# Two-group attention with output projection, then product-key routed experts

A Trainium2 kernel in raw Bass, and a series of changes to it. Each change is traced through the code, then its result is given.

The kernel works on nine tiles of 128 rows, eight prompt tiles and one sample tile. For each tile the sync queue loads `xT`, the gpsimd engine's `gain` multiplies it in place, and the tensor engine's `project` builds five column blocks in PSUM. The scalar engine's `piece` copies each block out with the scale `rstd[:, 0:1]`, which a scalar-engine root and the vector engine's `invert_rms` produce. Scores, exponentials and transposes of one tile are interleaved with the next tile's projections, and a second part gathers expert rows into a ring of ten slots by indirect DMA. Every engine runs its own instruction stream, and only semaphore counts order reads and writes between them.

## The inputs

The reference program's inputs, by name, type and shape:

~~~text
x_prompt: float32 [1, 1024, 1024]
x_sample: float32 [8, 16, 1024]
cache_a_k: float32 [1, 8, 256, 8, 64]
cache_a_v: float32 [1, 8, 256, 8, 64]
cache_b_k: float32 [1, 8, 128, 2, 64]
cache_b_v: float32 [1, 8, 128, 2, 64]
norm1_g: float32 [1, 1024]
w_in: float32 [1, 1024, 2304]
rel_bias: float32 [1, 8, 320]
sinks: float32 [1, 8]
out_norm_a_g: float32 [1, 512]
out_norm_b_g: float32 [1, 512]
w_out: float32 [1, 1024, 1024]
norm2_g: float32 [1, 1024]
w_query: float32 [1, 1024, 2048]
sub_keys: float32 [1, 8, 2, 128, 128]
expert_u: float32 [1, 16384, 1024]
expert_v: float32 [1, 16384, 1024]
norm_f_g: float32 [1024]
~~~

## The kernel

This version passes the check below. Parts that the changes do not touch are left out, as marked.

~~~python
import concourse.bass as bass
from concourse import mybir
from concourse.alu_op_type import AluOpType as ALU
from contextlib import ExitStack
F32 = mybir.dt.float32
U32 = mybir.dt.uint32
BF16 = mybir.dt.bfloat16
ACT = mybir.ActivationFunctionType
AX_X = mybir.AxisListType.X
P = 128
D = 1024
KD = D // P
HD = 64
H = 8
AW = H * HD
NT_PROMPT = 8
NT = 9
W_IN = 3 * AW + AW + 4 * HD
A_BLK = 5
A_KEYS = A_BLK * P
B_KEYS = 2 * P
STREAMS = 8
FR = 16
CA = 256
CB = 128
EPS = 1e-6
SCALE = HD ** -0.5
NEG = -1e30
LOWEST = -3.0e38
NKEYS = 128
TOPK = 16
ROWS = [TOPK // (i + 1) for i in range(TOPK)]
CAND = sum(ROWS)
SLOTS = H * TOPK
RING = 10
FIRST_BLOCK = 4
QSP = 2
FOURS = SLOTS // 4
COLLECT_AT, SQUARES_AT, FINISH_AT = 0, 4, 5
STEP_LENGTH = {"halves": 4, "sums": 6, "best": 3, "experts": 6}
SELECTION = []
# ... lines 42 to 64 left out
PE_AT, ACT_AT, DVE_AT = {}, {}, {}
# ... lines 66 to 72 left out
PE_EARLY = {30: [("x2T",)], 31: [("q", 0, 0)]}
ACT_EARLY = {29: [("norm",)], 31: [("x2T",)]}
DVE_EARLY = {29: [("norm",)]}
FIRST_SHARE = (20, 26, 26, 10, 10, 10, 10, 48)
FIRST_LEAD = (0, 6, 6, 6, 6, 6, 6, 0)
FIRST_AT = {b: ([], []) for b in range(8)}
# ... lines 79 to 84 left out
ARENA = 56000
V_RING, VB_RING = 6, 3
Z_IN = 3 * AW + P
BLOCKS = (0, 1, 3, 4, 2)
PIECES = range(5)
FILL = ((2, 4), (2, 4), (4, 2), (2, 4), (2, 2), (2, 2), (2, 2), (2, 2))
FILL_SAMPLE = ((2, 6), (2, 6), (2, 6), (2, 6), (2, 6), (0, 0), (0, 0), (0, 0))
def fill(t, m, behind):
    counts = FILL if t + 1 < NT_PROMPT else FILL_SAMPLE
    first = sum(sum(c) for c in counts[:m]) + (counts[m][0] if behind else 0)
    return [(i // KD, i % KD) for i in range(first, first + counts[m][behind])]
def ends(t, m, behind):
    return [k for k, j in fill(t, m, behind) if j == KD - 1]
OUT_ORDER = ((1, 0, 2), (1, 1, 3), (0, 0, 6), (0, 1, 7))
OUT_ORDER_SAMPLE = ((1, 0, 0), (1, 1, 1), (0, 0, 6), (0, 1, 7))
S_A, S_B = slice(0, CA + FR), slice(CA + 2 * FR, CA + 3 * FR + CB)
S_KEYS = S_B.stop
class Chain:
    def __init__(self, eng, sem):
        self.eng, self.sem, self.n = eng, sem, 0
    def restart(self):
        self.settle()
        self.eng.sem_clear(self.sem)
        self.n = 0
    def mark(self, ins):
        ins.then_inc(self.sem, 1)
        self.n += 1
    def pass_on(self):
        self.eng.sem_inc(self.sem, 1)
        self.n += 1
        self.settle()
    def settle(self):
        self.eng.wait_ge(self.sem, self.n)
# ... lines 118 to 130 left out
def build(nc, ins, outs):
# ... lines 132 to 134 left out
    h_dram = nc.dram_tensor("h_scratch", (NT * P, D), F32, kind="Internal").ap()
    ctx = ExitStack()
    with ctx:
        def sem(name):
            return ctx.enter_context(nc.semaphore(name))
        PS = ctx.enter_context(nc.psum_tensor("PS", [P, 8, 512], F32))
        ident_t = ctx.enter_context(nc.sbuf_tensor("ident", [P, P], F32))
        ident = ident_t[:, :]
        eps = ctx.enter_context(nc.sbuf_tensor("eps", [P, 1], F32))[:, :]
        arena_t = ctx.enter_context(nc.sbuf_tensor("arena", [P, ARENA], F32))
# ... lines 145 to 148 left out
        def carve(*shape):
            n = 1
            for s in shape:
                n *= s
            v = arena_t[:, top[0]:top[0] + n]
            top[0] += n
            assert top[0] <= ARENA, top[0]
            if len(shape) == 2:
                v = v.rearrange("p (a b) -> p a b", a=shape[0])
            return v
# ... lines 159 to 162 left out
        RING_AT = shared_top
# ... lines 164 to 179 left out
        STATE_AT = top[0]
# ... lines 181 to 204 left out
        EARLY_AT = top[0]
        v_0, vb_0, vb_1 = carve(AW), carve(P), carve(P)
        top[0] += 3
        ROWS_AT = top[0]
# ... lines 209 to 216 left out
        PT, OA, OB, OB_SAMPLE, SSQ, UNIT = 4, 6, 2, 7, 5, 7
        Q_FIRST, K_FIRST = 2, 3
# ... lines 219 to 231 left out
        proj_psum = sem("proj_psum")
        z_ready = sem("z_ready")
        kv_stored = sem("kv_stored")
        qkT_psum = sem("qkT_psum")
# ... lines 236 to 267 left out
        drcp_ready = sem("drcp_ready")
        dp_ready = sem("dp_ready")
        dpT_psum = sem("dpT_psum")
        dpT_ready = sem("dpT_ready")
        do_psum = sem("do_psum")
        def a_blocks(t):
            return min(t + 1, A_BLK)
        def b_blocks(t):
            return min(t + 1, 2)
        def has_own(t, m):
            return m < 4 and a_blocks(t) == A_BLK
        def owns(pair):
            return sum(has_own(q // 8, q % 8) for q in range(pair + 1))
        def width(t, m):
            return P * (a_blocks(t) if m < 4 else b_blocks(t))
        def out_place(t, i):
            return (OUT_ORDER if t < NT_PROMPT else OUT_ORDER_SAMPLE)[i]
        def flat(bank):
            return PS[:, bank:bank + 2, :].rearrange("p a b -> p (a b)")
        uv = [arena_t[:, RING_AT + 2 * D * ((r + FIRST_BLOCK) % RING):][:, 0:2 * D] for r in range(RING)]
        assert STATE_AT == RING_AT + 2 * D * RING
        def carve_parts():
            return [carve(D // 2).bitcast(BF16) for _ in range(3)]
        top[0] = STATE_AT
        hb_1, hb_2 = carve(D), carve(D)
        parts_1 = carve_parts()
        top[0] += D // 2
        gf_bc = carve(D)
        expert_T1 = carve(SLOTS).bitcast(U32)
        gate_T1 = carve(SLOTS)
        a_dot = [carve(4) for _ in range(2)]
# ... lines 299 to 335 left out
        ACC, Q_BANK, K_BANK = 0, 6, 7
# ... lines 337 to 371 left out
        def xb(n):
            b = 2 + 2 * (n % 2)
            return PS[:, b:b + 2, :].rearrange("p a b -> p (a b)")
        with nc.Block() as block:
            @block.sync
            def _(sp):
                def load_turned(t):
                    if t:
                        sp.wait_ge(proj_psum, 5 * t)
                    sp.dma_start(xT.rearrange("p a b -> p (a b)"), xT_in[t * P:(t + 1) * P, :]).then_inc(xT_loaded, 16)
                w_v = w_in.rearrange("(k p) n -> p k n", p=P)
                sp.dma_start(g1_sb, g1).then_inc(g1_in, 16)
                load_turned(0)
                for c in BLOCKS:
                    cols = slice(512 * c, min(512 * c + 512, W_IN))
                    for half in range(2):
                        ks = slice(4 * half, 4 * half + 4)
                        sp.dma_start(w_in_sb[:, ks, cols], w_v[:, ks, cols]).then_inc(w_in_in[c][half], 16)
                    if c == BLOCKS[0]:
                        sp.dma_start(x_sb[0], x_prompt[0:P, :]).then_inc(x_in[0], 16)
                load_turned(1)
                sp.dma_start(x_sb[1], x_prompt[P:2 * P, :]).then_inc(x_in[1], 16)
                sp.dma_start(x_sb[2], x_prompt[2 * P:3 * P, :]).then_inc(x_in[2], 16)
                sp.dma_start(g_ab_sb, g_ab).then_inc(const_in, 16)
                sp.dma_start(sink_sb[:, 0:H], sinks[0:1, :].broadcast_to([P, H])).then_inc(const_in, 16)
                sp.dma_start(sink_sb[:, H:H + 2], sink_rows).then_inc(const_in, 16)
                sp.dma_start(bias_a_sb, bias_a).then_inc(const_in, 16)
                sp.dma_start(bias_b_sb, bias_b).then_inc(const_in, 16)
                sp.dma_start(w_out_sb, w_out.rearrange("(k p) n -> p k n", p=P)).then_inc(w_out_in, 16)
                def store_kv(t):
                    sp.wait_ge(z_ready, 5 * t + 5)
                    sample = t == NT_PROMPT
                    rows = slice(0, P) if sample else slice((t - 4) * P, (t - 3) * P)
                    sp.dma_start((ak_s if sample else ak_p)[rows, :], z[:, AW:2 * AW]).then_inc(kv_stored, 16)
                    sp.dma_start((av_s if sample else av_p)[rows, :], v_ring[t % V_RING]).then_inc(kv_stored, 16)
                    if t >= NT_PROMPT - 1:
                        sp.dma_start(bk_s if sample else bk_p, z[:, 3 * AW:Z_IN]).then_inc(kv_stored, 16)
                        sp.dma_start(bv_s if sample else bv_p, vb_ring[t % VB_RING]).then_inc(kv_stored, 16)
                def store_h(t):
                    sp.wait_ge(h_ready, 4 * t + 4)
                    sp.dma_start(h_dram[t * P:(t + 1) * P, :], x_sb[t % 3]).then_inc(h_stored, 16)
                    sp.wait_ge(h_stored, 16 * t + 16)
                def load_keys(b):
                    q = cache_k_in[b % 2]
                    sp.dma_start(ckT_sb[b % 2].rearrange("p a b -> p (a b)"), ckT[b * P:(b + 1) * P, :]).then_inc(q, 16)
                    sp.dma_start(ckbT_sb[b % 2], ckbT[b * P:(b + 1) * P, :]).then_inc(q, 16)
                def load_cached_values(b):
                    q = cache_v_in[b % 2]
                    sp.dma_start(cv_sb[b % 2], cv[b * CA:(b + 1) * CA, :].rearrange("(a p) c -> p a c", p=P)).then_inc(q, 16)
                    sp.dma_start(cvb_sb[b % 2], cvb[b * P:(b + 1) * P, :]).then_inc(q, 16)
                def load_new_values(b):
                    q, fr = cache_v_in[b % 2], slice(b * FR, (b + 1) * FR)
                    sp.dma_start(vnew_sb[b % 2][0:FR, :], av_s[fr, :]).then_inc(q, 16)
                    sp.dma_start(vnew_sb[b % 2][32:32 + FR, 0:P], bv_s[fr, :]).then_inc(q, 16)
                def store(t):
                    sp.wait_ge(y_ready, t + 1)
                    sp.dma_start(y_p[t * P:(t + 1) * P, :] if t < NT_PROMPT else y_s, hb[t % 3]).then_inc(y_stored, 16)
                for t in range(NT_PROMPT):
                    if t >= 4:
                        store_kv(t)
                    if t >= 1:
                        store_h(t - 1)
                        if t + 2 < NT:
                            rows = x_prompt[(t + 2) * P:(t + 3) * P, :] if t + 2 < NT_PROMPT else x_sample
                            sp.dma_start(x_sb[(t + 2) % 3], rows).then_inc(x_in[(t + 2) % 3], 16)
                    if t + 2 < NT:
                        load_turned(t + 2)
                sp.dma_start(hb[0], h_dram[0:P, :]).then_inc(h_in[0], 16)
                def load_query_weights(k):
                    cols = slice(512 * k, 512 * k + 512)
                    sp.dma_start(w_query_sb[:, :, cols], w_query.rearrange("(k p) n -> p k n", p=P)[:, :, cols])\
                      .then_inc(w_query_in[k], 16)
# ... lines 444 to 483 left out
            def _(pool):
                ch = Chain(pool, pool_chain)
                ch.mark(pool.memset(ident, 0.0))
                ch.settle()
                pool.memset(eps, EPS).then_inc(ident_ready, 1)
                pool.wait_ge(ident_ready, 1)
                pool.affine_select(out=ident, in_=ident, compare_op=ALU.not_equal, fill=1.0, base=0,
                                   pattern=[[-1, P]], channel_multiplier=1).then_inc(ident_ready, 1)
                pool.wait_ge(ident_ready, 2)
                def gain(t):
                    if t == 0:
                        pool.wait_ge(g1_in, 16)
                    pool.wait_ge(xT_loaded, 16 * (t + 1))
                    pool.tensor_tensor(xT, xT, g1_sb.unsqueeze(2).broadcast_to([P, KD, P]), ALU.mult).then_inc(xT_ready, 1)
                gain(0)
                pool.memset(ones, 1.0).then_inc(masks, 1)
                pool.wait_ge(masks, 1)
                pool.memset(qT[:, KD * P:KD * P + FR], 0.0).then_inc(masks, 1)
                pool.wait_ge(masks, 2)
                pool.wait_ge(const_in, 16 * 5)
                pool.memset(bias_a_sb[0:64, :, A_KEYS - 64:A_KEYS], NEG).then_inc(masks, 1)
                pool.wait_ge(masks, 3)
                pool.memset(bias_a_sb[64:P, :, 0:64], NEG).then_inc(masks, 1)
                pool.wait_ge(masks, 4)
                for t in range(1, NT):
                    gain(t)
                pool.wait_ge(kv_stored, 16 * 14)
                pool.wait_ge(wo_psum, 4 * NT_PROMPT)
                pool.iota(rank, pattern=[[1, CAND]], base=0, channel_multiplier=0,
                          allow_small_or_imprecise_dtypes=True).then_inc(rank_ready, 1)
                pool.wait_ge(rank_ready, 1)
                ch.mark(pool.memset(pick, 0.0))
                ch.settle()
                for i, z in enumerate(wz):
                    pool.memset(z, 0.0).then_inc(zeros_ready, 1)
                    pool.wait_ge(zeros_ready, i + 1)
                pool.affine_select(out=pick, in_=pick, compare_op=ALU.not_equal, fill=1.0, base=0,
                                   pattern=[[-1, P]], channel_multiplier=1).then_inc(pick_ready, 1)
                pool.wait_ge(pick_ready, 1)
                for t in range(NT):
                    pool.wait_ge(routed, t + 1)
                    for o in range(SLOTS):
                        n = t * SLOTS + o
                        tok = 32 * (o % 4) + o // 4
                        r = n % RING
                        if n == 0:
                            pool.wait_ge(do_psum, STREAMS)
                            pool.wait_ge(ssq_psum, NT)
                        if n == RING - FIRST_BLOCK:
                            pool.wait_ge(wo_psum, 4 * NT)
                        if n >= RING and (n - RING) % 4 == 0:
                            pool.wait_ge(four_used, (n - RING) // 4 + 1)
                        pool.indirect_dma_start(
                            out=uv[r], out_offset=None, in_=experts,
                            in_offset=bass.IndirectOffsetOnAxis(ap=expert_T[t % 2][:, tok:tok + 1], axis=0))\
                            .then_inc(uv_in[r], 16)
            @block.scalar
            def _(act):
                def norm(t):
                    act.wait_ge(x_in[t % 3], 16 * (t // 3) + 16)
                    if t >= 2:
                        act.wait_ge(ssq_psum, t - 1)
                    act.activation(xn_flat, x_sb[t % 3], ACT.Square, accum_out=ss[:, 0:1]).then_inc(ss_ready, 1)
                    act.wait_ge(ss_ready, t + 1)
                    act.activation(rstd[:, 0:1], ss[:, 0:1], ACT.Sqrt, bias=eps, scale=1.0 / D).then_inc(rms_ready, 1)
                def piece(t, k):
                    c, scale = BLOCKS[k], rstd[:, 0:1]
                    act.wait_ge(proj_psum, 5 * t + k + 1)
                    if k == 0:
                        act.wait_ge(rstd_ready, t + 1)
                    if c == 1 and t >= 5:
                        act.wait_ge(kv_stored, 32 * (t - 4) if t < NT_PROMPT else 16 * 10)
                    if c in (2, 4) and t >= 2:
                        act.wait_ge(o_psum, 8 * (t - 1))
                    if c == 2:
                        act.activation(v_ring[t % V_RING], PS[:, UNIT, :], ACT.Copy, scale=scale).then_inc(z_ready, 1)
                    elif c == 4:
                        act.activation(vb_ring[t % VB_RING], PS[:, UNIT, P:2 * P], ACT.Copy, scale=scale)
                        act.activation(z[:, 3 * AW:Z_IN], PS[:, UNIT, 0:P], ACT.Copy, scale=scale).then_inc(z_ready, 1)
                    else:
                        at = {0: 0, 1: AW, 3: 2 * AW}[c]
                        act.activation(z[:, at:at + AW], PS[:, UNIT, :], ACT.Copy, scale=scale).then_inc(z_ready, 1)
                def queries(t):
                    for i, (bank, half) in enumerate(((0, 0), (PT, 1))):
                        act.wait_ge(qkT_psum, 4 * t + 2 * i + 1)
                        act.mul(qT[:, 4 * P * half:4 * P * (half + 1)], PS[:, bank, :], SCALE).then_inc(qT_ready, 1)
                def exps(t, m):
                    w = width(t, m)
                    for h in range(2):
                        c = 2 * m + h
                        act.wait_ge(nm_ready, 8 * t + m + 1)
                        act.activation(sc[2 * (m % 2) + h][:, 0:w], sc[2 * (m % 2) + h][:, 0:w], ACT.Exp,
                                       bias=nm[:, c:c + 1], accum_out=den[:, c:c + 1]).then_inc(e_ready, 1)
                    if m >= 4:
                        act.wait_ge(sd_ready, 4 * t + m - 3)
                        act.activation(es[:, 2 * m - 8:2 * m - 6], sd[:, 2 * m - 8:2 * m - 6], ACT.Exp).then_inc(es_ready, 1)
                def evacuate(t, m):
                    w = min(width(t, m), 4 * P)
                    for h in range(2):
                        act.wait_ge(pT_psum, 16 * t + 2 * m + h + 1)
                        act.wait_ge(o_psum, 8 * t + m)
                        act.copy(pT[:, h, 0:w // P, :].rearrange("p a b -> p (a b)"), PS[:, PT + h, 0:w]).then_inc(pT_ready, 1)
                def evacuate_own(t, m):
                    act.wait_ge(own_psum, owns(8 * t + m))
                    act.copy(pT[:, :, A_BLK - 1, :], PS[:, PT, 0:2 * P].rearrange("p (a b) -> p a b", a=2))\
                       .then_inc(own_ready, 1)
                def output(t, g, bank):
                    if t < NT_PROMPT:
                        act.wait_ge(o_psum, 8 * t + 4 + 4 * g)
# ... lines 593 to 596 left out
                    half = slice(4 * g, 4 * g + 4)
                    act.copy(oT[:, half, :].rearrange("p a b -> p (a b)"), PS[:, bank, :]).then_inc(oT_ready, 1)
                    act.wait_ge(oT_ready, 2 * t + g + 1)
                    squares_of = xn if t < NT_PROMPT else sq_s
                    act.activation(squares_of[:, half, :], oT[:, half, :], ACT.Square).then_inc(sq_ready, 1)
                def out_rms(t):
                    act.wait_ge(sso_ready, t + 1)
                    act.activation(rstd[:, 1:3], ss[:, 1:3], ACT.Sqrt, bias=eps, scale=1.0 / AW).then_inc(rmso_ready, 1)
                def stream(b):
                    for r in range(2):
# ... lines 607 to 615 left out
                def stream_turned(b):
                    for r in range(2):
                        act.wait_ge(dpT_psum, 2 * b + r + 1)
                        if b:
                            act.wait_ge(do_psum, b)
                        act.copy(pT[:, r, 0:3, :].rearrange("p a b -> p (a b)"), PS[:, PT + r, 0:3 * P]).then_inc(dpT_ready, 1)
                        act.copy(pT[0:48, r, 3, :], PS[0:48, PT + r, 3 * P:4 * P]).then_inc(dpT_ready, 1)
                def stream_normalise(b):
                    q = b % 2
                    act.wait_ge(drcp_ready, b + 1)
                    for r in range(2):
                        for g, cols in enumerate((S_A, S_B)):
                            w, c = sc_s[2 * q + r][:, cols], 4 * q + 2 * g + r
                            act.activation(w, w, ACT.Copy, scale=rcp[:, c:c + 1]).then_inc(dp_ready, 1)
                def route(t, step, k=0):
                    p = t % 2
                    queries_in, keys_in = (Q_FIRST, K_FIRST) if t == 0 else (Q_BANK, K_BANK)
                    if step == "norm":
                        act.wait_ge(h_in[t % 3], 16 * (t // 3) + 16)
                        act.activation(x2 if t else x2T_flat, hb[t % 3], ACT.Square, accum_out=ss2[:, 0:1]).then_inc(ss2_ready, 1)
                        act.wait_ge(ss2_ready, t + 1)
                        act.activation(rstd2[:, 0:1], ss2[:, 0:1], ACT.Sqrt, bias=eps, scale=1.0 / D)\
                           .then_inc(rms2_ready, 1)
                    if step == "x2T":
# ... lines 640 to 644 left out
                    if step == "keys":
                        act.wait_ge(key_psum, 4 * t + k + 1)
                        if t == 0 and k == 0:
                            act.wait_ge(h_stored, 16 * NT_PROMPT)
                        if 4 * t + k >= 2:
                            act.wait_ge(halves_done, 4 * t + k - 1)
                        at = 4 * (k % 2)
                        act.copy(s_sb[:, at:at + 4, :].rearrange("p a b -> p (a b)"), PS[:, keys_in, :])\
                           .then_inc(key_ready, 1)
                    if step == "gates":
# ... lines 655 to 657 left out
                        act.wait_ge(turn_psum, 2 * t + 2)
                        act.copy(gate_T[p], PS[:, keys_in, 0:P]).then_inc(gate_T_ready, 1)
                        act.wait_ge(gate_T_ready, t + 1)
                def squares(t):
                    act.wait_ge(acc_free, t + 1)
                    act.wait_ge(split_ready, 3 * min(t + 3, NT))
                    act.wait_ge(x2T_psum, min(t + 3, NT))
                    act.activation(x2, hb[t % 3], ACT.Square, accum_out=ss2[:, 1:2]).then_inc(ssf_ready, 1)
                    act.wait_ge(ssf_ready, t + 1)
                    act.activation(rstd2[:, 1:2], ss2[:, 1:2], ACT.Sqrt, bias=eps, scale=1.0 / D)\
                       .then_inc(rmsf_ready, 1)
                act.wait_ge(ident_ready, 2)
                norm(0)
                for k in PIECES:
                    piece(0, k)
                queries(0)
                norm(1)
                for t in range(NT_PROMPT):
                    exps(t, 0)
                    for m in range(8):
                        if m < 7:
                            exps(t, m + 1)
                        if m == 4:
                            output(t, 0, OA)
                        for k in ends(t, m, 0):
                            piece(t + 1, k)
                        evacuate(t, m)
                        for k in ends(t, m, 1):
                            piece(t + 1, k)
                        if has_own(t, m):
                            evacuate_own(t, m)
                    output(t, 1, OB)
                    queries(t + 1)
                    if t + 1 == NT_PROMPT:
                        route(0, "norm")
                    out_rms(t)
                    if t + 2 < NT:
                        norm(t + 2)
                route(0, "x2T")
                stream(0)
                stream_normalise(0)
                route(0, "q", 0)
                for b in range(STREAMS):
# ... lines 701 to 707 left out
                    if b < 3:
                        route(0, "q", b + 1)
                output(NT_PROMPT, 0, OA)
                output(NT_PROMPT, 1, OB_SAMPLE)
                route(0, "gates")
# ... lines 713 to 715 left out
                for t in range(NT):
                    for f in range(FOURS):
# ... lines 718 to 731 left out
                        for g in range(4):
                            tok = 32 * g + f
                            act.activation(wz[n % 2][:, g, 31:32], a_gelu[n % 2][:, g:g + 1], ACT.Copy,
                                           scale=gate_T[t % 2][:, tok:tok + 1]).then_inc(wgt_ready, 1)
                squares(NT - 1)
            @block.vector
            def _(dve):
                ch = Chain(dve, dve_chain)
                def norm(t):
                    dve.wait_ge(rms_ready, t + 1)
                    if t:
                        dve.wait_ge(z_ready, 5 * t)
                    invert_rms(dve, ch, rstd[:, 0:1], ss[:, 0:1], newton[:, :, 0:1], D)
                    dve.sem_inc(rstd_ready, 1)
                def keys(t):
                    slot = slice(t * P, (t + 1) * P)
                    k_to = k_all[:, :, slot] if t < NT_PROMPT else k_new
                    dve.wait_ge(qkT_psum, 4 * t + 2)
                    dve.tensor_copy(k_to, PS[:, 1, :].rearrange("p (a b) -> p a b", a=4)).then_inc(kT_ready, 1)
                    dve.wait_ge(qkT_psum, 4 * t + 4)
                    dve.tensor_copy(kb_all[:, slot] if t < NT_PROMPT else kb_new, PS[:, SSQ, 0:P]).then_inc(kT_ready, 1)
                def out_rms(t):
                    dve.wait_ge(ssq_psum, t + 1)
                    dve.tensor_copy(ss[:, 1:3], PS[:, SSQ, 2 * P:2 * P + 2]).then_inc(sso_ready, 1)
                    dve.wait_ge(rmso_ready, t + 1)
                    invert_rms(dve, ch, rstd[:, 1:3], ss[:, 1:3], newton, AW)
                def residual(t, i):
                    group, half, bank = out_place(t, i)
                    cols = slice(512 * half, 512 * half + 512)
                    dve.wait_ge(wo_psum, 4 * t + i + 1)
                    if i >= 2:
                        dve.wait_ge(h_ready, 4 * t + 2)
                    dve.scalar_tensor_tensor(out=x_sb[t % 3][:, cols], in0=PS[:, bank, :], scalar=rstd[:, 1 + group:2 + group],
                                             in1=x_sb[t % 3][:, cols], op0=ALU.mult, op1=ALU.add).then_inc(h_ready, 1)
                def reduce(t, m):
                    pair, w = 8 * t + m, width(t, m)
                    dve.wait_ge(s_psum, pair + 1)
                    for h in range(2):
                        c = 2 * m + h
                        if pair >= 2:
                            dve.wait_ge(pT_psum, 2 * (pair - 2) + h + 1)
                            if has_own((pair - 2) // 8, (pair - 2) % 8):
                                dve.wait_ge(own_psum, owns(pair - 2))
                        if m < 4:
                            s, bias, floor = flat(2 * h)[:, 0:w], bias_a_sb[:, c, A_KEYS - w:A_KEYS], LOWEST
                        else:
                            s, bias = PS[:, h, 0:w], bias_b_sb[:, 4 * h + m - 4, B_KEYS - w:B_KEYS]
                            floor = sink_sb[:, c - 8:c - 7]
                        dve.tensor_tensor_reduce(sc[2 * (m % 2) + h][:, 0:w], s, bias, 1.0, floor, ALU.add, ALU.max,
                                                 m_sb[:, c:c + 1]).then_inc(s_read, 1)
                    dve.wait_ge(s_read, 2 * pair + 2)
                    dve.tensor_scalar(nm[:, 2 * m:2 * m + 2], m_sb[:, 2 * m:2 * m + 2], -1.0, None, ALU.mult)\
                       .then_inc(nm_ready, 1)
                    if m >= 4:
                        dve.wait_ge(nm_ready, pair + 1)
                        dve.tensor_tensor(sd[:, 2 * m - 8:2 * m - 6], nm[:, 2 * m:2 * m + 2],
                                          sink_sb[:, 2 * m - 8:2 * m - 6], ALU.add).then_inc(sd_ready, 1)
# ... lines 789 to 816 left out
                def stream_reciprocals(b):
                    q = b % 2
                    dve.wait_ge(de_ready, 4 * b + 4)
                    dve.wait_ge(des_ready, b + 1)
                    ch.mark(dve.tensor_tensor(den[:, 4 * q + 2:4 * q + 4], den[:, 4 * q + 2:4 * q + 4], es[:, 2 * q:2 * q + 2],
                                              ALU.add))
                    ch.settle()
                    dve.reciprocal(rcp[:, 4 * q:4 * q + 4], den[:, 4 * q:4 * q + 4]).then_inc(drcp_ready, 1)
                def dot(t, o):
                    n = t * SLOTS + o
                    r = n % RING
                    dve.wait_ge(xb_ready, n + 1)
                    dve.wait_ge(uv_in[r], 16 * (n // RING + 1))
                    if n >= 8 and n % 4 == 0:
                        dve.wait_ge(gelu_ready, n // 4 - 1)
                    dve.tensor_tensor_reduce(uv[r][:, 0:D], uv[r][:, 0:D], xb(n), 1.0, 0.0, ALU.mult, ALU.add,
                                             a_dot[(n // 4) % 2][:, n % 4:n % 4 + 1]).then_inc(dots_ready, 1)
# ... lines 834 to 842 left out
                def route(t, step, k=0, h=0):
# ... lines 844 to 873 left out
                    if step == "sums":
# ... lines 875 to 881 left out
                        for i, w in enumerate(ROWS):
# ... lines 883 to 893 left out
                            at += w * m
                        assert at == CAND
                        ch.settle()
                    if step == "best":
# ... lines 898 to 928 left out
                        dve.tensor_copy(expert_T[p], PS[:, Q_FIRST if t == 0 else Q_BANK, 0:P]).then_inc(routed, 1)
                def collect(t):
                    dve.wait_ge(four_used, FOURS * (t + 1))
                    dve.tensor_tensor(hb[t % 3], PS[:, ACC:ACC + 2, :].rearrange("p a b -> p (a b)"), hb[t % 3], ALU.add)\
                       .then_inc(acc_free, 1)
                def finish(t):
                    dve.wait_ge(rmsf_ready, t + 1)
                    if t == 0:
                        dve.wait_ge(gf_in, 16)
                    invert_rms(dve, ch, rstd2[:, 1:2], ss2[:, 1:2], newton2, D)
                    ch.restart()
                    dve.scalar_tensor_tensor(out=hb[t % 3], in0=hb[t % 3], scalar=rstd2[:, 1:2], in1=gf_bc,
                                             op0=ALU.mult, op1=ALU.mult).then_inc(y_ready, 1)
                norm(0)
                keys(0)
                norm(1)
                dve.wait_ge(const_in, 16 * 5)
                dve.wait_ge(masks, 4)
                for t in range(NT_PROMPT):
                    if t:
                        residual(t - 1, 2)
                    reduce(t, 0)
                    if t:
                        residual(t - 1, 3)
                    for m in range(8):
                        normalise(t, m)
                        if m < 7:
                            reduce(t, m + 1)
                        if t == 0 and m == 3:
                            dve.wait_ge(w_out_in, 16)
                            for k in range(KD):
                                dve.tensor_scalar(w_out_sb[:, k, :], w_out_sb[:, k, :], g_ab_sb[:, k:k + 1], None, ALU.mult)\
                                   .then_inc(gw_ready, 1)
                    keys(t + 1)
                    out_rms(t)
                    if t + 1 == NT_PROMPT:
                        route(0, "norm")
                    residual(t, 0)
                    residual(t, 1)
                    if t + 2 < NT:
                        norm(t + 2)
                    ch.restart()
                residual(NT_PROMPT - 1, 2)
# ... lines 972 to 993 left out
                for t in range(NT):
                    for f in range(FOURS):
                        n = t * FOURS + f
                        for i in range(4):
                            dot(t, 4 * f + i)
                            if t and f == COLLECT_AT and i == 1:
                                collect(t - 1)
                            if t and f == FINISH_AT and i == 0:
                                finish(t - 1)
                        if t + 1 < NT:
# ... lines 1004 to 1006 left out
                            for step, *k in DVE_EARLY.get(f, ()):
                                route(t + 2, step, *k)
                collect(NT - 1)
                finish(NT - 1)
            @block.tensor
            def _(pe):
                def tr(bank, k, src):
                    return pe.transpose(PS[:, bank, k * P:(k + 1) * P], src, ident)
                def project(t, k, j):
                    c = BLOCKS[k]
                    if t == 0:
                        if j % 4 == 0:
                            pe.wait_ge(w_in_in[c][j // 4], 16)
                    if j == 0:
                        if k:
                            pe.wait_ge(z_ready, 5 * t + k)
                        else:
                            pe.wait_ge(xT_ready, t + 1)
                            if t >= 2:
                                pe.wait_ge(h_ready, 4 * (t - 1))
                                pe.wait_ge(z_ready, 5 * t)
                    w = min(512, W_IN - 512 * c)
                    mm = pe.matmul(PS[:, UNIT, 0:w], xT[:, j, :], w_in_sb[:, j, 512 * c:512 * c + w],
                                   start=(j == 0), stop=(j == KD - 1))
                    if j == KD - 1:
                        mm.then_inc(proj_psum, 1)
                def turn_qk(t):
                    pe.wait_ge(z_ready, 5 * t + 4)
                    if t:
                        pe.wait_ge(s_read, 16 * t)
                        pe.wait_ge(pT_ready, 16 * t)
                    for bank, z0 in ((0, 0), (1, AW), (PT, 2 * AW)):
                        for k in range(4):
                            mm = tr(bank, k, z[:, z0 + k * P:z0 + (k + 1) * P])
                        mm.then_inc(qkT_psum, 1)
                    if t:
                        out_squares(t - 1)
                    tr(SSQ, 0, z[:, 3 * AW:Z_IN]).then_inc(qkT_psum, 1)
                def out_squares(t):
                    for g in range(2):
                        pe.wait_ge(sq_ready, 2 * t + g + 1)
                        for k in range(4):
                            squares_of = xn if t < NT_PROMPT else sq_s
                            mm = pe.matmul(PS[:, SSQ, 2 * P + g:2 * P + g + 1], squares_of[:, 4 * g + k, :], ones,
                                           start=(k == 0), stop=(k == 3))
                    mm.then_inc(ssq_psum, 1)
                def scores(t, m):
                    if m or t:
# ... lines 1055 to 1061 left out
                    k0 = (t + 1) * P - w
                    for at in range(0, w, 4 * P):
                        n = min(w - at, 4 * P)
                        for h in range(2):
                            rows = slice(64 * h, 64 * h + 64)
                            keys = k_all[rows, m, k0 + at:k0 + at + n] if m < 4 else kb_all[rows, k0:k0 + n]
                            bank = 2 * h + at // (4 * P) if m < 4 else h
                            mm = pe.matmul(PS[:, bank, 0:n], qT[rows, m * P:(m + 1) * P], keys, start=True, stop=True)
                    mm.then_inc(s_psum, 1)
                def turn(t, m):
                    pair = 8 * t + m
                    if m == 0 and t:
                        pe.wait_ge(sso_ready, t)
                    if pair and has_own((pair - 1) // 8, (pair - 1) % 8):
                        pe.wait_ge(own_ready, owns(pair - 1))
                    for h in range(2):
# ... lines 1078 to 1080 left out
                        for k in range(min(width(t, m) // P, 4)):
                            mm = tr(PT + h, k, sc[2 * (m % 2) + h][:, k * P:(k + 1) * P])
                        mm.then_inc(pT_psum, 1)
                def turn_own(t, m):
                    pe.wait_ge(pT_ready, 2 * (8 * t + m) + 1)
                    for h in range(2):
                        mm = tr(PT, h, sc[2 * (m % 2) + h][:, 4 * P:A_KEYS])
                    mm.then_inc(own_psum, 1)
                def weigh(t, m):
                    pair, n = 8 * t + m, width(t, m) // P
# ... lines 1091 to 1093 left out
                    if m == 0:
                        pe.wait_ge(z_ready, 5 * t + 5)
                        if t:
                            pe.wait_ge(h_ready, 4 * t - 1)
                    for k in range(n):
                        for h in range(2):
# ... lines 1100 to 1105 left out
                            mm = pe.matmul(out, v, pT[:, h, k, :], start=(k == 0), stop=(k == n - 1))
                    mm.then_inc(o_psum, 1)
                def out_project(t, i):
                    group, half, bank = out_place(t, i)
# ... lines 1110 to 1112 left out
                    if bank == UNIT and t < NT_PROMPT:
                        pe.wait_ge(z_ready, 5 * t + 10)
                    for k in range(4 * group, 4 * group + 4):
                        mm = pe.matmul(PS[:, bank, :], oT[:, k, :], w_out_sb[:, k, 512 * half:512 * half + 512],
                                       start=(k % 4 == 0), stop=(k % 4 == 3))
                    mm.then_inc(wo_psum, 1)
                def stream_scores(b):
                    p = b % 2
# ... lines 1121 to 1129 left out
                    for c0, n, rhs, chunk in ((0, CA, lambda rows, j: ckT_sb[p][rows, j, :], 0),
# ... lines 1131 to 1133 left out
                        for j in range(4):
                            for r in range(2):
                                rows, q0 = slice(64 * r, 64 * r + 64), (chunk + j) * P + b * FR
                                mm = pe.matmul(PS[32 * j:32 * j + 32, r, c0:c0 + n], qT[rows, q0:q0 + 2 * FR],
                                               rhs(rows, j), start=True, stop=True)
                    mm.then_inc(ds_psum, 1)
                def stream_turn(b):
                    if b:
# ... lines 1142 to 1150 left out
                def stream_values(b):
# ... lines 1152 to 1164 left out
                    for i in range(2):
                        for r in range(2):
# ... lines 1167 to 1171 left out
                            mm = pe.matmul(out, v, w, start=(i == 0), stop=(i == 1))
                    mm.then_inc(do_psum, 1)
                def spread_x(n):
                    t, o = n // SLOTS, n % SLOTS
# ... lines 1176 to 1186 left out
                    for c in range(2):
                        for k in range(3):
                            mm = pe.matmul(PS[:, 2 + 2 * (n % 2) + c, :], pick[:, tok:tok + 1].broadcast_to([P, P]),
                                           parts[t % 2][k][:, 512 * c:512 * c + 512], start=(k == 0), stop=(k == 2))
                    mm.then_inc(xb_ready, 1)
                def weigh_experts(n, c):
                    t, f = n // FOURS, n % FOURS
# ... lines 1194 to 1203 left out
                    if c == 1:
                        mm.then_inc(four_used, 1)
                def route(t, step, k=0, l=0):
                    queries_in, keys_in = (Q_FIRST, K_FIRST) if t == 0 else (Q_BANK, K_BANK)
                    if step == "x2T":
# ... lines 1209 to 1218 left out
                        for j in range(KD):
                            mm = tr(bank + j // 4, j % 4, x2[:, j * P:(j + 1) * P])
                        mm.then_inc(x2T_psum, 1)
                    if step == "q":
                        if t == 0 and l == 0:
# ... lines 1224 to 1234 left out
                        if l == 3:
                            mm.then_inc(q_psum, 1)
                    if step == "keys":
                        pe.wait_ge(q_ready, 4 * t + k + 1)
# ... lines 1239 to 1242 left out
                        for l in range(4):
                            mm = pe.matmul(PS[:, keys_in, l * P:(l + 1) * P], qT2[:, l, :], subk_sb[:, 4 * k + l, :],
                                           start=True, stop=True)
                        mm.then_inc(key_psum, 1)
                    if step == "turn_experts":
                        pe.wait_ge(eidx_ready, H * t + H)
# ... lines 1249 to 1322 left out
def kernel(x_prompt, x_sample, cache_a_k, cache_a_v, cache_b_k, cache_b_v, norm1_g, w_in, rel_bias, sinks,
# ... lines 1324 to 1328 left out
    def turned_b(a):
        return a.reshape(2, 4, 64, *a.shape[1:]).swapaxes(0, 1).reshape(a.shape)
# ... lines 1331 to 1377 left out
    for name, a in arrays.items():
        a = np.ascontiguousarray(a)
        sent[f"in_{name}"] = a
        ins.append(nc.dram_tensor(f"in_{name}", a.shape, mb.dt.from_np(a.dtype), kind="ExternalInput").ap())
    shapes = [(1024, 1024), (128, 1024), (512, 512), (512, 512), (128, 128), (128, 128),
              (128, 512), (128, 512), (128, 128), (128, 128)]
    outs = [nc.dram_tensor(f"out_{i}", s, mb.dt.float32, kind="ExternalOutput").ap() for i, s in enumerate(shapes)]
# ... lines 1385 to 1390 left out
~~~

## The check

Each version is built for the chip and then run in the instruction-level simulator with its race detector on. The run must end, and the outputs must be finite and agree with the reference within bounds. A version can fail by a data race (a PSUM bank conflict among them), a semaphore race, a deadlock, NaN or inf, wrong values, a read of memory that it has not written, or a refusal by the build. The simulator fills memory that was never written with NaN and refuses most reads of bytes that still belong to an earlier tile.

## Change 1, to the kernel above

~~~diff
--- before.py
+++ after.py
@@ -280,6 +280,8 @@
             return sum(has_own(q // 8, q % 8) for q in range(pair + 1))
         def width(t, m):
             return P * (a_blocks(t) if m < 4 else b_blocks(t))
+        def unit(t, k):
+            return OA if t == 0 and k % 2 else UNIT
         def out_place(t, i):
             return (OUT_ORDER if t < NT_PROMPT else OUT_ORDER_SAMPLE)[i]
         def flat(bank):
@@ -389,15 +391,15 @@
                         sp.dma_start(w_in_sb[:, ks, cols], w_v[:, ks, cols]).then_inc(w_in_in[c][half], 16)
                     if c == BLOCKS[0]:
                         sp.dma_start(x_sb[0], x_prompt[0:P, :]).then_inc(x_in[0], 16)
-                load_turned(1)
                 sp.dma_start(x_sb[1], x_prompt[P:2 * P, :]).then_inc(x_in[1], 16)
-                sp.dma_start(x_sb[2], x_prompt[2 * P:3 * P, :]).then_inc(x_in[2], 16)
                 sp.dma_start(g_ab_sb, g_ab).then_inc(const_in, 16)
                 sp.dma_start(sink_sb[:, 0:H], sinks[0:1, :].broadcast_to([P, H])).then_inc(const_in, 16)
                 sp.dma_start(sink_sb[:, H:H + 2], sink_rows).then_inc(const_in, 16)
                 sp.dma_start(bias_a_sb, bias_a).then_inc(const_in, 16)
                 sp.dma_start(bias_b_sb, bias_b).then_inc(const_in, 16)
+                load_turned(1)
                 sp.dma_start(w_out_sb, w_out.rearrange("(k p) n -> p k n", p=P)).then_inc(w_out_in, 16)
+                sp.dma_start(x_sb[2], x_prompt[2 * P:3 * P, :]).then_inc(x_in[2], 16)
                 def store_kv(t):
                     sp.wait_ge(z_ready, 5 * t + 5)
                     sample = t == NT_PROMPT
@@ -540,14 +542,18 @@
             @block.scalar
             def _(act):
                 def norm(t):
+                    norm_squares(t)
+                    norm_root(t)
+                def norm_squares(t):
                     act.wait_ge(x_in[t % 3], 16 * (t // 3) + 16)
                     if t >= 2:
                         act.wait_ge(ssq_psum, t - 1)
                     act.activation(xn_flat, x_sb[t % 3], ACT.Square, accum_out=ss[:, 0:1]).then_inc(ss_ready, 1)
+                def norm_root(t):
                     act.wait_ge(ss_ready, t + 1)
                     act.activation(rstd[:, 0:1], ss[:, 0:1], ACT.Sqrt, bias=eps, scale=1.0 / D).then_inc(rms_ready, 1)
                 def piece(t, k):
-                    c, scale = BLOCKS[k], rstd[:, 0:1]
+                    c, scale, bank = BLOCKS[k], rstd[:, 0:1], unit(t, k)
                     act.wait_ge(proj_psum, 5 * t + k + 1)
                     if k == 0:
                         act.wait_ge(rstd_ready, t + 1)
@@ -556,13 +562,13 @@
                     if c in (2, 4) and t >= 2:
                         act.wait_ge(o_psum, 8 * (t - 1))
                     if c == 2:
-                        act.activation(v_ring[t % V_RING], PS[:, UNIT, :], ACT.Copy, scale=scale).then_inc(z_ready, 1)
+                        act.activation(v_ring[t % V_RING], PS[:, bank, :], ACT.Copy, scale=scale).then_inc(z_ready, 1)
                     elif c == 4:
-                        act.activation(vb_ring[t % VB_RING], PS[:, UNIT, P:2 * P], ACT.Copy, scale=scale)
-                        act.activation(z[:, 3 * AW:Z_IN], PS[:, UNIT, 0:P], ACT.Copy, scale=scale).then_inc(z_ready, 1)
+                        act.activation(vb_ring[t % VB_RING], PS[:, bank, P:2 * P], ACT.Copy, scale=scale)
+                        act.activation(z[:, 3 * AW:Z_IN], PS[:, bank, 0:P], ACT.Copy, scale=scale).then_inc(z_ready, 1)
                     else:
                         at = {0: 0, 1: AW, 3: 2 * AW}[c]
-                        act.activation(z[:, at:at + AW], PS[:, UNIT, :], ACT.Copy, scale=scale).then_inc(z_ready, 1)
+                        act.activation(z[:, at:at + AW], PS[:, bank, :], ACT.Copy, scale=scale).then_inc(z_ready, 1)
                 def queries(t):
                     for i, (bank, half) in enumerate(((0, 0), (PT, 1))):
                         act.wait_ge(qkT_psum, 4 * t + 2 * i + 1)
@@ -670,8 +676,10 @@
                 norm(0)
                 for k in PIECES:
                     piece(0, k)
+                    if k == 3:
+                        norm_squares(1)
                 queries(0)
-                norm(1)
+                norm_root(1)
                 for t in range(NT_PROMPT):
                     exps(t, 0)
                     for m in range(8):
@@ -941,13 +949,14 @@
                                              op0=ALU.mult, op1=ALU.mult).then_inc(y_ready, 1)
                 norm(0)
                 keys(0)
-                norm(1)
                 dve.wait_ge(const_in, 16 * 5)
                 dve.wait_ge(masks, 4)
                 for t in range(NT_PROMPT):
                     if t:
                         residual(t - 1, 2)
                     reduce(t, 0)
+                    if t == 0:
+                        norm(1)
                     if t:
                         residual(t - 1, 3)
                     for m in range(8):
@@ -1019,14 +1028,15 @@
                             pe.wait_ge(w_in_in[c][j // 4], 16)
                     if j == 0:
                         if k:
-                            pe.wait_ge(z_ready, 5 * t + k)
+                            if t or k >= 2:
+                                pe.wait_ge(z_ready, 5 * t + k if t else k - 1)
                         else:
                             pe.wait_ge(xT_ready, t + 1)
                             if t >= 2:
                                 pe.wait_ge(h_ready, 4 * (t - 1))
                                 pe.wait_ge(z_ready, 5 * t)
                     w = min(512, W_IN - 512 * c)
-                    mm = pe.matmul(PS[:, UNIT, 0:w], xT[:, j, :], w_in_sb[:, j, 512 * c:512 * c + w],
+                    mm = pe.matmul(PS[:, unit(t, k), 0:w], xT[:, j, :], w_in_sb[:, j, 512 * c:512 * c + w],
                                    start=(j == 0), stop=(j == KD - 1))
                     if j == KD - 1:
                         mm.then_inc(proj_psum, 1)
~~~

The first tile's projections alternate between banks `UNIT` and `OA`, two loads move later, and `norm(1)` is split on the scalar engine and moved behind `reduce(0, 0)` on the vector engine. Two things are to be checked: whether `z_ready` at `k - 1` guards each bank that `project(0, k)` overwrites, and whether every `piece(0, k)` has finished reading `rstd[:, 0:1]` before `norm_root(1)` writes it.

`unit(0, k)` gives `UNIT`, `OA`, `UNIT`, `OA`, `UNIT` for `k` from 0 to 4. `piece(0, k)` raises `z_ready` to `k + 1` once its bank is read. `project(0, 2)`, `project(0, 3)` and `project(0, 4)` wait for 1, 2 and 3, the counts of pieces 0, 1 and 2, which were the previous users of those banks. The first two projections open fresh banks, so this place holds.

`piece(0, 4)` fills `v_ring[0]` and reads `rstd[:, 0:1]` as its scale. `norm_squares(1)` is issued ahead of it, after `piece(0, 3)`, and supplies the `ss_ready` of 2 that `norm_root(1)` waits for. `queries(0)` waits for `qkT_psum` 1 and 3, and `turn_qk(0)` needs `z_ready` at only 4. No wait covers the fifth piece, so the Sqrt overwrites its scale unordered: a data race. The Trainium skill's ScalarE page gives back-to-back ACTIVATEs about 93 ns of overlap, so issue order alone does not show that a read has ended; the detector asks for a semaphore count that covers the piece.

Verdict: it fails with a data race.

Result: the version failed with a data race.

~~~text
RaceCondition: Single-core race (core 0)
WRITE(arena) without proper synchronization with prior op READ(arena) which is Activation instruction #9, but this WRITE is only synchronized with Activation instructions through #8.
Prior Instruction I-4072 : ACT Activation wait:S[proj_psum]>=5 out=[dt.float32@arena_set+44037:[[56000, 128], [1, 512]]] in=[dt.float32@PS_set+3584:[[4096, 128], [1, 512]], 0, dt.float32@arena_set+43950:[[56000, 128], [1, 1]], 0] func=ActivationFunctionType.Copy  update:S[z_ready]++1
Current Instruction I-4078 : ACT Activation wait:S[ss_ready]>=2 out=[dt.float32@arena_set+43950:[[56000, 128], [1, 1]]] in=[dt.float32@arena_set+43947:[[56000, 128], [1, 1]], dt.float32@eps_set:[[1, 128], [1, 1]], 0.0009765625, 0] func=ActivationFunctionType.Sqrt  update:S[rms_ready]++1
~~~

## Change 2, to the kernel above

~~~diff
--- before.py
+++ after.py
@@ -280,6 +280,8 @@
             return sum(has_own(q // 8, q % 8) for q in range(pair + 1))
         def width(t, m):
             return P * (a_blocks(t) if m < 4 else b_blocks(t))
+        def unit(t, k):
+            return OA if t == 0 and k % 2 else UNIT
         def out_place(t, i):
             return (OUT_ORDER if t < NT_PROMPT else OUT_ORDER_SAMPLE)[i]
         def flat(bank):
@@ -389,15 +391,15 @@
                         sp.dma_start(w_in_sb[:, ks, cols], w_v[:, ks, cols]).then_inc(w_in_in[c][half], 16)
                     if c == BLOCKS[0]:
                         sp.dma_start(x_sb[0], x_prompt[0:P, :]).then_inc(x_in[0], 16)
-                load_turned(1)
                 sp.dma_start(x_sb[1], x_prompt[P:2 * P, :]).then_inc(x_in[1], 16)
-                sp.dma_start(x_sb[2], x_prompt[2 * P:3 * P, :]).then_inc(x_in[2], 16)
                 sp.dma_start(g_ab_sb, g_ab).then_inc(const_in, 16)
                 sp.dma_start(sink_sb[:, 0:H], sinks[0:1, :].broadcast_to([P, H])).then_inc(const_in, 16)
                 sp.dma_start(sink_sb[:, H:H + 2], sink_rows).then_inc(const_in, 16)
                 sp.dma_start(bias_a_sb, bias_a).then_inc(const_in, 16)
                 sp.dma_start(bias_b_sb, bias_b).then_inc(const_in, 16)
+                load_turned(1)
                 sp.dma_start(w_out_sb, w_out.rearrange("(k p) n -> p k n", p=P)).then_inc(w_out_in, 16)
+                sp.dma_start(x_sb[2], x_prompt[2 * P:3 * P, :]).then_inc(x_in[2], 16)
                 def store_kv(t):
                     sp.wait_ge(z_ready, 5 * t + 5)
                     sample = t == NT_PROMPT
@@ -540,14 +542,18 @@
             @block.scalar
             def _(act):
                 def norm(t):
+                    norm_squares(t)
+                    norm_root(t)
+                def norm_squares(t):
                     act.wait_ge(x_in[t % 3], 16 * (t // 3) + 16)
                     if t >= 2:
                         act.wait_ge(ssq_psum, t - 1)
                     act.activation(xn_flat, x_sb[t % 3], ACT.Square, accum_out=ss[:, 0:1]).then_inc(ss_ready, 1)
+                def norm_root(t):
                     act.wait_ge(ss_ready, t + 1)
                     act.activation(rstd[:, 0:1], ss[:, 0:1], ACT.Sqrt, bias=eps, scale=1.0 / D).then_inc(rms_ready, 1)
                 def piece(t, k):
-                    c, scale = BLOCKS[k], rstd[:, 0:1]
+                    c, scale, bank = BLOCKS[k], rstd[:, 0:1], unit(t, k)
                     act.wait_ge(proj_psum, 5 * t + k + 1)
                     if k == 0:
                         act.wait_ge(rstd_ready, t + 1)
@@ -556,13 +562,13 @@
                     if c in (2, 4) and t >= 2:
                         act.wait_ge(o_psum, 8 * (t - 1))
                     if c == 2:
-                        act.activation(v_ring[t % V_RING], PS[:, UNIT, :], ACT.Copy, scale=scale).then_inc(z_ready, 1)
+                        act.activation(v_ring[t % V_RING], PS[:, bank, :], ACT.Copy, scale=scale).then_inc(z_ready, 1)
                     elif c == 4:
-                        act.activation(vb_ring[t % VB_RING], PS[:, UNIT, P:2 * P], ACT.Copy, scale=scale)
-                        act.activation(z[:, 3 * AW:Z_IN], PS[:, UNIT, 0:P], ACT.Copy, scale=scale).then_inc(z_ready, 1)
+                        act.activation(vb_ring[t % VB_RING], PS[:, bank, P:2 * P], ACT.Copy, scale=scale)
+                        act.activation(z[:, 3 * AW:Z_IN], PS[:, bank, 0:P], ACT.Copy, scale=scale).then_inc(z_ready, 1)
                     else:
                         at = {0: 0, 1: AW, 3: 2 * AW}[c]
-                        act.activation(z[:, at:at + AW], PS[:, UNIT, :], ACT.Copy, scale=scale).then_inc(z_ready, 1)
+                        act.activation(z[:, at:at + AW], PS[:, bank, :], ACT.Copy, scale=scale).then_inc(z_ready, 1)
                 def queries(t):
                     for i, (bank, half) in enumerate(((0, 0), (PT, 1))):
                         act.wait_ge(qkT_psum, 4 * t + 2 * i + 1)
@@ -670,8 +676,11 @@
                 norm(0)
                 for k in PIECES:
                     piece(0, k)
+                    if k == 3:
+                        norm_squares(1)
                 queries(0)
-                norm(1)
+                act.wait_ge(z_ready, 5)
+                norm_root(1)
                 for t in range(NT_PROMPT):
                     exps(t, 0)
                     for m in range(8):
@@ -941,13 +950,14 @@
                                              op0=ALU.mult, op1=ALU.mult).then_inc(y_ready, 1)
                 norm(0)
                 keys(0)
-                norm(1)
                 dve.wait_ge(const_in, 16 * 5)
                 dve.wait_ge(masks, 4)
                 for t in range(NT_PROMPT):
                     if t:
                         residual(t - 1, 2)
                     reduce(t, 0)
+                    if t == 0:
+                        norm(1)
                     if t:
                         residual(t - 1, 3)
                     for m in range(8):
@@ -1019,14 +1029,15 @@
                             pe.wait_ge(w_in_in[c][j // 4], 16)
                     if j == 0:
                         if k:
-                            pe.wait_ge(z_ready, 5 * t + k)
+                            if t or k >= 2:
+                                pe.wait_ge(z_ready, 5 * t + k if t else k - 1)
                         else:
                             pe.wait_ge(xT_ready, t + 1)
                             if t >= 2:
                                 pe.wait_ge(h_ready, 4 * (t - 1))
                                 pe.wait_ge(z_ready, 5 * t)
                     w = min(512, W_IN - 512 * c)
-                    mm = pe.matmul(PS[:, UNIT, 0:w], xT[:, j, :], w_in_sb[:, j, 512 * c:512 * c + w],
+                    mm = pe.matmul(PS[:, unit(t, k), 0:w], xT[:, j, :], w_in_sb[:, j, 512 * c:512 * c + w],
                                    start=(j == 0), stop=(j == KD - 1))
                     if j == KD - 1:
                         mm.then_inc(proj_psum, 1)
~~~

The first tile's projections alternate between banks `UNIT` and `OA`, two loads move later, and `norm(1)` is split, with a `z_ready` wait ahead of `norm_root(1)`, and runs after `reduce(0, 0)` on the vector engine. Two things are to be checked: whether `rstd[:, 0:1]` is written only after every `piece(0, k)` has read it, and whether `project(0, k)` overwrites only a bank already evacuated.

Each `piece(0, k)` reads `rstd[:, 0:1]` and adds one to `z_ready`. `piece(0, 3)` reads it twice, and the increment sits on the second activation, behind the first in ScalarE's strict FIFO queue. Five pieces make 5. `act.wait_ge(z_ready, 5)` stands directly before `norm_root(1)`, so the Sqrt writes after the last read, although the Square that feeds `ss_ready` 2 was issued before `piece(0, 4)`. The vector engine's `norm(1)` waits for `rms_ready` 2 and `z_ready` 5 before it writes the same column, and `piece(1, 0)` waits for `rstd_ready` 2 before reading it.

`unit(0, k)` alternates `UNIT` and `OA`, starting with `UNIT`. Projections 0 and 1 are the first users of their banks. Projections 2, 3 and 4 wait for `z_ready` at `k - 1`, which is 1, 2 and 3: the counts that pieces 0, 1 and 2 give after reading those very banks. Each `start=(j == 0)` matmul of tile 0 thus lands on a fresh or an evacuated bank.

Verdict: it passes the check.

Result: the version passed the check.

## Change 3, on top of change 2

~~~diff
--- before.py
+++ after.py
@@ -542,14 +542,10 @@
             @block.scalar
             def _(act):
                 def norm(t):
-                    norm_squares(t)
-                    norm_root(t)
-                def norm_squares(t):
                     act.wait_ge(x_in[t % 3], 16 * (t // 3) + 16)
                     if t >= 2:
                         act.wait_ge(ssq_psum, t - 1)
                     act.activation(xn_flat, x_sb[t % 3], ACT.Square, accum_out=ss[:, 0:1]).then_inc(ss_ready, 1)
-                def norm_root(t):
                     act.wait_ge(ss_ready, t + 1)
                     act.activation(rstd[:, 0:1], ss[:, 0:1], ACT.Sqrt, bias=eps, scale=1.0 / D).then_inc(rms_ready, 1)
                 def piece(t, k):
@@ -676,11 +672,8 @@
                 norm(0)
                 for k in PIECES:
                     piece(0, k)
-                    if k == 3:
-                        norm_squares(1)
                 queries(0)
-                act.wait_ge(z_ready, 5)
-                norm_root(1)
+                norm(1)
                 for t in range(NT_PROMPT):
                     exps(t, 0)
                     for m in range(8):
@@ -950,14 +943,13 @@
                                              op0=ALU.mult, op1=ALU.mult).then_inc(y_ready, 1)
                 norm(0)
                 keys(0)
+                norm(1)
                 dve.wait_ge(const_in, 16 * 5)
                 dve.wait_ge(masks, 4)
                 for t in range(NT_PROMPT):
                     if t:
                         residual(t - 1, 2)
                     reduce(t, 0)
-                    if t == 0:
-                        norm(1)
                     if t:
                         residual(t - 1, 3)
                     for m in range(8):
~~~

The scalar engine's `norm` becomes one function again, called for tile 1 after `queries(0)` without the explicit `z_ready` wait, and the vector engine's `norm(1)` returns to just after `keys(0)`. Two things are to be checked: whether the `ss_ready` wait in `norm(1)` orders its `rstd[:, 0:1]` write after `piece(0, 4)`'s read, and whether the vector engine's `rms_ready` wait can be met at its new place.

`norm(1)` on the scalar engine is issued after all five `piece(0, k)` and `queries(0)`. Its Square touches `x_sb[1]`, `xn_flat` and `ss[:, 0:1]`, not `rstd`, and raises `ss_ready` from 1 to 2. The Trainium skill's PSUM page calls ScalarE's queue strict FIFO and lets an engine-attached increment fire on completion. `act.wait_ge(ss_ready, t + 1)` with `t` 1 therefore covers `piece(0, 4)` as well, because the Square now comes behind it, and the Sqrt writes `rstd[:, 0:1]` after that read.

On the vector engine `norm(1)` waits for `rms_ready` 2 and `z_ready` 5. The Sqrt that gives the former needs `x_in[1]` at 16, whose load is issued ahead of `load_turned(1)` and its `proj_psum` wait. `queries(0)` before it needs `qkT_psum` 1 and 3, and `keys(0)` needs 2 and 4; `turn_qk(0)` supplies all four once `z_ready` is 4. None of these waits for vector work that follows `keys(0)`, so no circle forms and `rstd_ready` reaches 2.

Verdict: it passes the check.

Result: the version passed the check.
